# A change to a kernel

A Trainium2 kernel in Tile. Each change is traced through the code before it is run; then its result is given, and at the end why.

## The inputs

From the reference program:

~~~python
D_MODEL = 1024
BATCH = 1
SEQ = 1024
DEPTH = 1
GRID_W = 64
CTX_LEN = 256
HG_DK = 128
HG_WIDTH = D_MODEL // 2
HG_HEADS = HG_WIDTH // HG_DK
HG_CHUNK = 64
SC_WIDTH = D_MODEL // 4
SC_TAPS = 3
SG_WIDTH = D_MODEL // 4
SG_HEADS = 4
SG_HEAD_DIM = SG_WIDTH // SG_HEADS
SG_CHUNK = 128
MIX_WIDTH = HG_WIDTH + SC_WIDTH + SG_WIDTH
HG_STATE_COLS = 3 * HG_WIDTH
IN_COLS = 5 * HG_WIDTH + 3 * SC_WIDTH + 2 * SG_WIDTH
D_FF = 2816
N_MOD = 6
ALPHA = (2 * DEPTH) ** 0.25
BETA = (8 * DEPTH) ** -0.25
EPS = 1e-6
TINY = 1e-30
O_Q = 3 * HG_WIDTH
O_G = 4 * HG_WIDTH
O_SC = 5 * HG_WIDTH
O_SG = O_SC + 3 * SC_WIDTH
F32 = jnp.float32
_first_inputs = first_inputs
_narrow_inputs = first_inputs
D_RWKV = 512
HEAD_SIZE = 64
N_RWKV_HEADS = D_RWKV // HEAD_SIZE
D_CONV = D_MODEL - D_RWKV
CONV_WIDTH = 31
D_DECAY_LORA = 64
D_AAA_LORA = 64
D_GATE_LORA = 128
D_FF_2 = 4 * D_MODEL
RMS_EPS = 1e-6
GN_EPS = 64e-5
LN_EPS = 1e-5
D_IN = D_RWKV_IN + 2 * D_CONV
HEAD_DIM = 64
SB_HEADS = 8
def setup_inputs(seed=0):
    out = dict(first_inputs(seed))
    for name, value in second_inputs(seed + 1).items():
        if name != "x":
            out[name + "_2"] = value
    for name, value in third_inputs(seed + 2).items():
        if name != "x":
            out[name + "_3"] = value
    return out
def setup_inputs(seed=0):
    import zlib
    import numpy as np
    out = dict(_drawn_inputs(seed))
    spreads = {}
    factors = {'c_3': 3.293,
     'w_ada_3': 3.169,
     'b_ada_3': 8.0,
     'norm_g_3': 8.0,
     'w_in_3': 3.057,
     'sinks_3': 8.0,
     'w_out_3': 3.113,
     'final_g_3': 5.638}
    for name, (base, spread) in spreads.items():
        noise = np.random.default_rng([zlib.crc32(name.encode()), seed]).standard_normal(out[name].shape)
        drawn = base * np.exp(spread * noise) if base else spread * noise
        out[name] = jnp.asarray(drawn.astype(out[name].dtype))
    for name, factor in factors.items():
        out[name] = (out[name] * factor).astype(out[name].dtype)
    return out
~~~

## The kernel

This version passes the check below. Parts that the changes do not touch are left out, as marked.

~~~python
import math
from contextlib import ExitStack, nullcontext
import concourse.bass as bass
import concourse.tile as tile
from concourse import mybir
F32 = mybir.dt.float32
F32R = mybir.dt.float32r
I32 = mybir.dt.int32
ACT = mybir.ActivationFunctionType
ALU = mybir.AluOpType
AX = mybir.AxisListType
PSUM = bass.MemoryType.PSUM
DRAM = bass.MemoryType.DRAM
ALPHA = 2.0 ** 0.25
TINY = 1e-30
LN_EPS_1 = 1e-6
NPART = 8
# ... lines 18 to 25 stand in the diff
STICK = (2,) * 16
def f32(ap):
    return ap.bitcast(F32)
class Kern:
    def __init__(self, ctx, tc, a, out):
        self.ctx, self.tc, self.nc, self.a, self.out = ctx, tc, tc.nc, a, out
        self.raws = {}
        self.const = ctx.enter_context(tc.tile_pool(name="const", bufs=1, reuse_waits="tile"))
        self.wp = ctx.enter_context(tc.tile_pool(name="wp", bufs=1, reuse_waits="tile"))
# ... lines 35 to 51 left out
    def constants(self):
        nc, p = self.nc, self.const
        self.ident = p.tile([128, 128], F32, name="ident")
        nc.vector.memset(self.ident, 1.0)
        nc.gpsimd.affine_select(out=self.ident, in_=self.ident, pattern=[[1, 128]], base=0,
# ... lines 57 to 69 left out
    def columns(self, specs, pool, psum, tag):
        nc = self.nc
        total = sum(s.shape[0] for _, s in specs)
        cols = self.const.tile([128, total], F32, name=tag)
        res, base, at = {}, 0, 0
# ... lines 75 to 77 left out
        flat = [(s, i) for _, s in specs for i in range(s.shape[0])]
        while base < total:
# ... lines 80 to 89 left out
            ps = psum.tile([128, 512], F32, tag="sm", name="ps")
            nc.tensor.transpose(ps[:, :n], rows[:n, :], self.ident[:n, :n])
# ... lines 92 to 94 left out
    def anchor(self, engine=mybir.EngineType.PE):
# ... lines 96 to 104 left out
        pool, bufs = (self.hlp, 1) if self.hlc == 3 else (self.wp, 3)
# ... lines 106 to 120 left out
    def w_b(self, w, r0, nk, c0, n, scale=None, hl=None, low=None):
        raw = self.wp.tile([128, nk, n], F32, tag="raw", name="raw", bufs=2)
        self.nc.sync.dma_start(out=raw, in_=w[r0:r0 + 128 * nk, c0:c0 + n].rearrange("(k p) c -> p k c", p=128))
        if scale is not None:
            self.nc.gpsimd.tensor_tensor(out=raw, in0=raw, in1=scale[:, None, :].to_broadcast([128, nk, n]), op=ALU.mult)
# ... lines 126 to 129 left out
    def mm3(self, ps, terms, after=None):
# ... lines 131 to 137 left out
    def proj_a(self, ps, hl, xt, after=None):
        self.mm3(ps, [(hl[:, 0, k * 128:(k + 1) * 128], hl[:, 1, k * 128:(k + 1) * 128],
                       xt[k][:, 0], xt[k][:, 1]) for k in range(8)], after)
    def terms_b(self, xt, t, hls, nk, n, k0=0):
        r = []
        for i, hl in enumerate(hls):
            for j in range(nk):
                k = k0 + i * nk + j
                r.append((xt[k][:, 0, t * 128:(t + 1) * 128], xt[k][:, 1, t * 128:(t + 1) * 128],
                          hl[:, 0, j * n:(j + 1) * n], hl[:, 1, j * n:(j + 1) * n]))
        return r
    def power(self, out, x, scale, eps, n):
        nc = self.nc
        nc.gpsimd.tensor_scalar(out=out, in0=x, scalar1=scale, scalar2=eps, op0=ALU.mult, op1=ALU.add)
# ... lines 152 to 154 left out
        st = pool.tile([128, 2, 6], F32, tag="st", name="st", bufs=3)
# ... lines 156 to 169 left out
    def ln_apply_act(self, out, x, mv, pool):
# ... lines 171 to 174 left out
        nc.scalar.activation(out=out, in_=x, func=ACT.Identity, scale=mv[:, 1:2], bias=nb)
    def to_cm(self, tiles, kb, psum, n=4, tag="sm"):
        ps = psum.tile([128, 512], F32, tag=tag, name="tps")
        for t in range(n):
            self.nc.tensor.transpose(ps[:, t * 128:(t + 1) * 128], tiles[t][:, kb * 128:(kb + 1) * 128], self.ident)
        return ps
    def put(self, dst, src, scale, bias, tmp, low=None):
        nc = self.nc
        nc.vector.tensor_scalar(out=tmp, in0=src, scalar1=scale, scalar2=bias, op0=ALU.mult, op1=ALU.add)
# ... lines 184 to 189 left out
    def put_scaled(self, dst, ps, scale):
        nc = self.nc
        nc.scalar.activation(out=dst[:, 0], in_=ps, func=ACT.Identity, scale=scale)
        nc.vector.scalar_tensor_tensor(out=dst[:, 1], in0=ps, scalar=scale, in1=f32(dst[:, 0]),
                                       op0=ALU.mult, op1=ALU.subtract)
    def cond_columns(self, pool, psum):
# ... lines 196 to 202 left out
        ps = psum.tile([128, 512], F32, tag="sm", name="ps")
        nc.tensor.transpose(ps[:, :16], rows, self.ident[:16, :16])
        self.cc = self.const.tile([128, 2, 8], F32, name="cc")
        nc.vector.tensor_copy(self.cc, ps[:, :16].rearrange("p (s k) -> p s k", s=2))
    def ada_rows(self, pool, psum, beside):
        nc, a = self.nc, self.a
        mod = pool.tile([2, 2048], F32, name="mod")
        acc = [psum.tile([128, 512], F32, tag="mm", name="aps") for _ in range(4)]
        own = [pool.tile([128, 512], F32, name=f"own{i}") for i in range(2)]
# ... lines 212 to 215 left out
        for k in range(8):
            ws = [f32(x.tile([128, 2, 512], F32R, tag="xt", name="adaw")).rearrange("p x t -> p (x t)") for x in (self.xta, self.xtb)]
            for h in range(2):
                for c in ([slice(0, 512), slice(512, 1024)] if k == 0 else [slice(0, 1024)]):
                    nc.sync.dma_start(out=ws[h][:, c], in_=a["ada_w"][0, k * 128:(k + 1) * 128, h * 1024 + c.start:h * 1024 + c.stop])
            w = [ws[j // 2][:, j % 2 * 512:j % 2 * 512 + 512] for j in range(4)]
            for j in range(3):
                nc.tensor.matmul(acc[j][0:2, :], lhsT=self.cc[:, :, k], rhs=w[j], start=(k == 0), stop=(k == 7))
            for i in range(2):
                if k == 0:
                    nc.vector.tensor_scalar(out=own[i], in0=w[3], scalar1=self.cc[:, i, 0:1], scalar2=None, op0=ALU.mult)
                else:
                    nc.vector.scalar_tensor_tensor(out=own[i], in0=w[3], scalar=self.cc[:, i, k:k + 1], in1=own[i],
# ... lines 229 to 233 left out
        for i in range(2):
            nc.tensor.matmul(acc[3][0:2, :], lhsT=sel[:, i], rhs=own[i], start=(i == 0), stop=(i == 1))
        ps = psum.tile([128, 512], F32, tag="sm", name="ps")
        for j in range(4):
            c = slice(j * 512, (j + 1) * 512)
            nc.vector.tensor_tensor(out=mod[:, c], in0=acc[j][0:2, :], in1=mod[:, c], op=ALU.add)
            for i in range(4 * j, 4 * j + 4):
                nc.tensor.transpose(ps[:, 2 * i:2 * i + 2], mod[:, i * 128:(i + 1) * 128], self.ident[:2, :2])
# ... lines 242 to 244 left out
    def ada_rest(self, pool, wpool, psum):
        nc, a = self.nc, self.a
        self.mod34 = self.const.tile([128, 2, 8], F32, name="mod34")
        for m in (2, 3, 4, 5):
            for half in range(2):
                c0 = m * 1024 + half * 512
                acc = pool.tile([128, 512], F32, tag="aacc", name="aacc", bufs=2)
                for k in range(8):
# ... lines 253 to 256 left out
                    if k == 0:
                        nc.vector.tensor_scalar(out=acc, in0=w, scalar1=self.cc[:, 0, 0:1], scalar2=None, op0=ALU.mult)
                    else:
                        nc.vector.scalar_tensor_tensor(out=acc, in0=w, scalar=self.cc[:, 0, k:k + 1], in1=acc,
                                                       op0=ALU.mult, op1=ALU.add)
                yield
                ps = psum.tile([128, 512], F32, tag="sm", name="ps")
                if m in (2, 5):
                    g = wpool.tile([128, 2, 512], F32, tag="v", name="agate", bufs=4)[0:1, 0]
                    nc.sync.dma_start(out=g, in_=a["ada_b"][:, c0:c0 + 512])
                    nc.tensor.matmul(ps[0:1], lhsT=self.ones[:, 0:1], rhs=acc, start=True, stop=True)
                    nc.vector.tensor_tensor(out=g, in0=ps[0:1], in1=g, op=ALU.add)
                    nc.sync.dma_start(out=self.rowd[m // 5:m // 5 + 1, half * 512:(half + 1) * 512], in_=g)
                else:
                    for j in range(4):
                        nc.tensor.matmul(ps[:, j:j + 1], lhsT=acc[:, j * 128:(j + 1) * 128], rhs=self.ones[:, 0:1],
# ... lines 273 to 289 left out
    def norm_load(self, src, t0, n, pool, bufs, after=None):
        xh = []
        for t in range(t0, t0 + n):
# ... lines 293 to 297 left out
            xh.append(x)
        return xh
    def norm_cm(self, xh, pool, psum):
        res = []
        for kb in range(8):
# ... lines 303 to 305 left out
            res.append(x)
# ... lines 307 to 328 left out
    def gla_gates(self, ps, f, k, col):
        nc = self.nc
        nc.scalar.activation(out=f, in_=ps, func=ACT.Sigmoid)
        nc.scalar.activation(out=k, in_=ps, func=ACT.Sigmoid, scale=-1.0)
# ... lines 333 to 338 left out
    def gla_ctx(self, pool, spool, psum, xtc, vc):
        nc = self.nc
        w = self.a["w_in"][0]
        f = [pool.tile([128, 1024], F32, tag="g", name="cf") for _ in range(2)]
        k = [pool.tile([128, 1024], F32, tag="g", name="ck") for _ in range(2)]
        for d in range(2):
            for h in range(4):
                hl = self.w_a(w, 512 + d * 512 + h * 128, nc.vector if h else None)
                ps = psum.tile([128, 512], F32, tag="mm", name="mps")
                self.proj_a(ps[:, :256], hl, xtc)
                c = slice(h * 256, h * 256 + 256)
                self.gla_gates(ps[:, :256], f[d][:, c], k[d][:, c], None)
                self.gla_gates_end(f[d][:, c], k[d][:, c], d * 4 + h)
        t2 = [pool.tile([128, 512], F32, tag="tot2", name="tot2") for _ in range(2)]
        m, tf, tb, at = 1, f[0], f[1], 0
# ... lines 354 to 364 left out
        for d in range(2):
# ... lines 366 to 368 left out
            for c in range(2):
                ps = psum.tile([128, 512], F32, tag="sm", name="ps")
                for h in range(4):
                    j = h * 256 + c * 128
                    nc.tensor.transpose(ps[:, h * 128:(h + 1) * 128], k[d][:, j:j + 128], self.ident)
                nc.scalar.copy(kt[:, c], ps.rearrange("p (h k) -> p h k", h=4))
            pss = []
            for c in (first, second):
                ps = psum.tile([128, 512], F32, tag="sm", name="ps")
# ... lines 378 to 380 left out
                pss.append(ps)
# ... lines 382 to 385 left out
            s0.append(s)
        return s0
    def gla_project(self, h, pool, psum, xts, anchors):
        after = iter([a for a, n in zip(anchors, BESIDE) for _ in range(n)])
# ... lines 390 to 392 left out
        for d in range(2):
# ... lines 394 to 396 left out
            for hf in range(2):
                ps = psum.tile([128, 512], F32, tag="mm", name="mps")
                self.proj_a(ps, hl, xts[hf], after)
                c = slice(hf * 512, hf * 512 + 512)
# ... lines 401 to 407 left out
            ps = psum.tile([128, 512], F32, tag="mm", name="mps")
# ... lines 409 to 423 left out
            ps = psum.tile([128, 4, 128], F32, tag="sm", name="ps")
# ... lines 425 to 433 left out
        m, tf, tb, at = 1, f[0], f[1], 0
# ... lines 435 to 439 left out
                pss = [psum.tile([128, 4, 128], F32, tag="sm", name="ps") for _ in range(2)]
# ... lines 441 to 475 left out
        st = []
# ... lines 477 to 479 left out
                ps = psum.tile([128, 512], F32, tag="sm", name="ps")
# ... lines 481 to 489 left out
                ps = psum.tile([128, 4, 128], F32, tag="sm", name="ps")
# ... lines 491 to 504 left out
            ps = psum.tile([128, 4, 128], F32, tag="sm", name="ps")
# ... lines 506 to 529 left out
            ps = psum.tile([128, 512], F32, tag="mm", name="mps")
# ... lines 531 to 539 left out
            ps = psum.tile([128, 512], F32, tag="mm", name="mps")
# ... lines 541 to 545 left out
    def short_conv(self, i, xts, pool, psum, rest):
        nc = self.nc
        w = self.a["w_in"][0]
        cw = self.cols["sc_w"]
# ... lines 550 to 556 left out
            ps = psum.tile([128, 512], F32, tag="mm", name="mps")
# ... lines 558 to 562 left out
            ps = psum.tile([128, 512], F32, tag="mm", name="mps")
# ... lines 564 to 566 left out
        acc = pool.tile([128, 1024], F32, tag="g", name="acc")
# ... lines 568 to 574 left out
            ps = psum.tile([128, 512], F32, tag="mm", name="mps")
# ... lines 576 to 579 left out
    def spatial_values(self, xts, pool, psum, anchors):
# ... lines 581 to 585 left out
        bias = pool.tile([128, 2, 128], F32, name="sgbias")
# ... lines 587 to 591 left out
        ps = psum.tile([128, 512], F32, tag="sm", name="ps")
# ... lines 593 to 598 left out
        after = iter([a for a, n in zip(anchors, BESIDE) for _ in range(2 * n)])
# ... lines 600 to 602 left out
            ps = psum.tile([128, 512], F32, tag="mm", name="mps")
# ... lines 604 to 614 left out
        for y, x, st in parts:
# ... lines 616 to 619 left out
        for y, x, st in parts:
# ... lines 621 to 630 left out
                ps = psum.tile([128, 4, 128], F32, tag="sm", name="ps")
# ... lines 632 to 644 left out
    def mixers_1(self):
        nc, tc, a = self.nc, self.tc, self.a
        with ExitStack() as es:
# ... lines 648 to 702 left out
            gp = es.enter_context(tc.tile_pool(name="a_g", bufs=1, reuse_waits="tile"))
# ... lines 704 to 710 left out
            vh, wt, bias = self.spatial_values(xts, gp, psum, anchors)
# ... lines 712 to 718 left out
                    ps = psum.tile([128, 512], F32, tag="mm", name="mps")
# ... lines 720 to 741 left out
    def load_mixed(self, dst, k, c0, n, at=0):
# ... lines 743 to 748 left out
    def ffn_1(self, mts, psum, pes):
# ... lines 750 to 768 left out
                    ps = psum.tile([128, 512], F32, tag="mm", name="mps")
# ... lines 770 to 789 left out
        with ExitStack() as es:
# ... lines 791 to 796 left out
            cw, cb = self.cols["ffn_cw"], self.cols["ffn_cb"]
            hid = {}
            acts = {}
            def conv(j):
                pad = apad[j % 2]
                acc = p.tile([128, 16, 64], F32, tag="cacc", name="cacc", bufs=2)
                hl = self.w_a(up, j * 128)
                for hf in range(2):
                    ps = psum.tile([128, 8, 64], F32, tag="mm", name="mps")
                    self.proj_a(ps, hl, xts[hf])
                    nc.scalar.copy(pad[:, 1 + hf * 8:9 + hf * 8, 1:65], ps)
                    nc.scalar.activation(out=acc[:, hf * 8:hf * 8 + 8], in_=ps, func=ACT.Identity,
                                         scale=cw[:, 4 * 22 + j:4 * 22 + j + 1], bias=cb[:, j:j + 1])
                    if hf == 0:
                        yield
                for i in range(9):
                    if i != 4:
                        nc.vector.scalar_tensor_tensor(out=acc, in0=pad[:, i // 3:i // 3 + 16, i % 3:i % 3 + 64],
                                                       scalar=cw[:, i * 22 + j:i * 22 + j + 1], in1=acc,
                                                       op0=ALU.mult, op1=ALU.add)
                nc.scalar.activation(out=acc, in_=acc, func=ACT.Gelu)
                acts[j] = acc
            def gated(j):
                hl = self.w_a(up, 2816 + j * 128)
                acc = acts.pop(j).rearrange("p r c -> p (r c)")
                for hf in range(2):
                    ps = psum.tile([128, 512], F32, tag="mm", name="mps")
                    self.proj_a(ps, hl, xts[hf])
                    v = acc[:, hf * 512:hf * 512 + 512]
# ... lines 826 to 829 left out
            def down(g):
                for ch in range(2):
                    c = slice(ch * 512, ch * 512 + 512)
                    hl = self.w_b(a["ffn_down"][0], 256 * g, 2, ch * 512, 512, scale=gate[:, c])
                    for t in range(8):
                        ps = psum.tile([128, 512], F32, tag="sm", name="dps")
# ... lines 836 to 843 left out
            for _ in range(2):
# ... lines 845 to 847 left out
            for j in range(1, 22):
                if j + 1 < 22:
                    for _ in conv(j + 1):
# ... lines 851 to 858 left out
            rows = [self.xtb.tile([128, 2, 512], F32R, tag="xt", name="row") for _ in range(3)]
# ... lines 860 to 862 left out
            hls = [[self.w_b(a["ffn_down"][0], 256 * g, 2, ch * 512, 512, scale=gate[:, ch * 512:ch * 512 + 512])
                    for g in (9, 10)] for ch in range(2)]
            self.load_ahead(a["w_in_2"][0], (12 * 128, 13 * 128))
            for t in range(8):
                x = xs[t]
                for ch in range(2):
                    c = slice(ch * 512, ch * 512 + 512)
                    ps = psum.tile([128, 512], F32, tag="sm", name="dps")
                    hs = [hid[j, t // 4] for j in range(18, 22)]
                    self.mm3(ps, self.terms_b(hs, t % 4, hls[ch], 2, 512))
# ... lines 873 to 886 left out
    def open_half(self, hf, load=True, first=False):
# ... lines 888 to 890 left out
        xs = [xp.tile([128, 1024], F32, tag="x", name="x") for _ in range(4)]
# ... lines 892 to 901 left out
    def rms_cm(self, xs, hf, pool, psum, xts, put):
        nc = self.nc
        xh = []
        for t in range(4 * hf, 4 * hf + 4):
# ... lines 906 to 908 left out
            xh.append(y)
# ... lines 910 to 913 left out
    def rms_scale(self, x, junk, pool):
        r = self.rms_stat(x, junk, pool)
        self.nc.scalar.activation(out=x, in_=x, func=ACT.Copy, scale=r)
    def put_half_2(self, xs, hf, psum, dsts):
        for kb in range(8):
            dst = dsts[kb] if dsts else self.xtb.tile([128, 2, 512], F32R, tag="xt", name="xt")
            self.put_scaled(dst, self.to_cm(xs, kb, psum, tag="sm" if hf else "mm"), self.c2["norm_mix"][:, kb:kb + 1])
            if not dsts:
                self.nc.sync.dma_start(out=self.xt1d[kb * 128:(kb + 1) * 128, :], in_=f32(dst).rearrange("p x t -> p (x t)"))
    def rms_stat(self, x, junk, pool):
        nc = self.nc
        r = pool.tile([128, 1], F32, tag="rs", name="rs", bufs=4)
        nc.scalar.activation(out=junk, in_=x, func=ACT.Square, accum_out=r)
# ... lines 927 to 1009 left out
    def shift_mix(self, i, hf, xts, psum, out):
# ... lines 1011 to 1014 left out
        ps = psum.tile([128, 512], F32, tag="mm", name="mps")
        yield from self.parts(ps, hl, xts[hf])
        nc.scalar.activation(out=out, in_=ps, func=ACT.Copy, scale=mu1)
# ... lines 1018 to 1024 left out
    def rwkv_lora(self, hf, xts, pool, psum, res):
# ... lines 1026 to 1035 left out
        def two():
            yield from self.shift_mix(13, hf, xts, psum, second)
            nc.scalar.activation(out=res[1], in_=res[1], func=ACT.Tanh, scale=0.5)
# ... lines 1039 to 1047 left out
    def rwkv_pre(self, g2, q, rkv, tw, lw, pool, psum):
        nc, c2, m2 = self.nc, self.c2, self.m2
        s = slice(q * 256, q * 256 + 256)
        k, r, v = [x[:, :, s] for x in rkv]
        col = lambda n, b: c2[n][:, 2 * g2 + b:2 * g2 + b + 1]
        wcol = lambda b: slice((2 * g2 + b) * 128, (2 * g2 + b) * 128 + 128)
# ... lines 1054 to 1057 left out
        new = lambda: psum.tile([128, 2, 256], F32, tag="sm", name="ps")
        sq = e("sq")
        for b in range(2):
            nc.scalar.activation(out=sq[:, b], in_=k[:, b], func=ACT.Square, scale=col("k_k", b))
        ps = flat(new())
# ... lines 1063 to 1074 left out
        for b in range(2):
            nc.scalar.activation(out=sg[:, b], in_=psd[:, b], func=ACT.Tanh, bias=col("w0", b), scale=0.5)
# ... lines 1077 to 1083 left out
        nc.scalar.activation(out=gt[:, :, 1:65], in_=flat(sg).rearrange("p (c t) -> p c t", c=8), func=ACT.Exp, scale=-kap)
# ... lines 1085 to 1087 left out
        nc.scalar.activation(out=flat(gi), in_=flat(sg), func=ACT.Exp, scale=kap)
# ... lines 1089 to 1091 left out
        for b in range(2):
            nc.scalar.activation(out=a[:, b], in_=psa[:, b], func=ACT.Tanh, bias=col("a0", b), scale=0.5)
        ps = flat(new())
        for t in range(4):
            nc.tensor.transpose(ps[:, t * 128:(t + 1) * 128], flat(rb)[:, t * 128:(t + 1) * 128], self.ident)
# ... lines 1097 to 1102 left out
        for b in range(2):
            nc.scalar.activation(out=a1[:, b], in_=a[:, b], func=ACT.Identity, scale=col("k_a", b),
                                 bias=self.ka1[:, 2 * g2 + b:2 * g2 + b + 1])
# ... lines 1106 to 1122 left out
        for b in range(2):
            for h in range(2):
                hp = slice(h * 64, h * 64 + 64)
                ps = psum.tile([128, 4, 128], F32, tag="sm", name="ps")
                for c in range(4):
                    nc.tensor.matmul(ps[:, c], lhsT=bk4[hp, b, c, h:h + 2].rearrange("p x s -> p (x s)"),
                                     rhs=ar4[hp, b, c].rearrange("p x s -> p (x s)"), start=True, stop=True)
# ... lines 1130 to 1136 left out
        ps = flat(new()).rearrange("p (t d) -> p t d", t=4)
        for t in range(4):
            nc.tensor.transpose(ps[:, t], v[:, t // 2, t % 2 * 128:t % 2 * 128 + 128], self.ident)
# ... lines 1140 to 1146 left out
        for h in range(2):
            hp = slice(h * 64, h * 64 + 64)
            ps = flat(new()).rearrange("p (b c d) -> p b c d", b=2, c=4)
            for b in range(2):
                for c in range(4):
                    nc.tensor.transpose(ps[:, b, c], bk4[hp, b, c, h:h + 2].rearrange("p x s -> p (x s)"), self.ident[hp, hp])
            nc.scalar.copy(bkt[:, :, h], ps)
            yield
        ps = new()
        nc.tensor.matmul(flat(ps), lhsT=m2["b64"], rhs=flat(a1), start=True, stop=True)
# ... lines 1157 to 1161 left out
        ps = flat(new()).rearrange("p (b c d) -> p b c d", b=2, c=4)
        for b in range(2):
            for c in range(4):
                for h in range(2):
                    o = slice(64 - 64 * h, 128 - 64 * h)
                    nc.tensor.matmul(ps[h * 64:h * 64 + 64, b, c], lhsT=sa[o, b, h, c], rhs=uv[o, 4 * b + c, h], start=True, stop=True)
        w1 = pool.tile([128, 2, 4, 64], F32, tag="w1", name="w1", bufs=2)
        nc.scalar.copy(w1, ps)
        return ar4, sb, bkt, uv.rearrange("p (b c) x t -> p b c x t", b=2), yf, w1, gl, bon
    def rwkv_chain(self, st, z, pool, psum):
# ... lines 1172 to 1178 stand in the diff
            for b in range(2):
                for hp in hps:
                    nc.tensor.matmul(pc[hp, 0, b], lhsT=ar[hp, b, c, 0], rhs=z[hp, b], start=True, stop=True)
            yield
            rh = pool.tile([128, 2, 64], F32, tag="rh", name="rh", bufs=2)
            nc.vector.tensor_tensor(out=rh, in0=pc[:, 0], in1=w1[:, :, c], op=ALU.add)
            for b in range(2):
                for hp in hps:
                    nc.tensor.matmul(pc[hp, 1, b], lhsT=yf[hp, 4 * b + c], rhs=rh[hp, b], start=True, stop=True)
            yield
            nc.vector.tensor_copy(uv[0:64, :, c, 0], pc[0:64, 1])
            nc.scalar.copy(uv[64:128, :, c, 1], pc[64:128, 1])
            zg = pool.tile([128, 2, 64], F32, tag="zg", name="zg", bufs=1)
            nc.gpsimd.tensor_tensor(out=zg, in0=z, in1=glv[:, :, c:c + 1].to_broadcast([128, 2, 64]), op=ALU.mult)
            for b in range(2):
                for h, hp in enumerate(hps):
                    nc.tensor.matmul(pc[hp, 2, b], lhsT=bkt[:, b, h, c], rhs=uv[:, b, c, h], start=True, stop=True)
            yield
            zn = pool.tile([128, 2, 64], F32, tag="z", name="z", bufs=4)
            for b in range(2):
                nc.vector.scalar_tensor_tensor(out=zn[:, b], in0=pc[:, 2, b], scalar=glv[:, b, c:c + 1], in1=zg[:, b],
                                               op0=ALU.mult, op1=ALU.add)
            to = hps[c % 2]
            for b in range(2):
                for h, hp in enumerate(hps):
                    o = yp[h][to, c // 2, b]
                    nc.tensor.matmul(o, lhsT=ar[hp, b, c, 1], rhs=z[hp, b], start=True, stop=False)
                    nc.tensor.matmul(o, lhsT=sb[:, b, h, c], rhs=uv[:, b, c, h], start=False, stop=True)
            z = zn
            yield
        st = pool.tile([128, 2, 8], F32, tag="gnst", name="gnst", bufs=2)
        y = pool.tile([128, 8, 64], F32, tag="y", name="y", bufs=1)
        for i in range(8):
            nc.scalar.activation(out=y[:, i], in_=yp[i % 2][:, i // 4, i // 2 % 2], func=ACT.Copy, accum_out=st[:, 0, i:i + 1])
        yield
        return z, y, st
    def rwkv_post(self, g2, q, y, st, bon, sgd, lg, pool, psum):
        nc, c2 = self.nc, self.c2
        nc.gpsimd.tensor_scalar(out=st[:, 0], in0=st[:, 0], scalar1=-1.0 / 64, scalar2=1.0, op0=ALU.mult, op1=ALU.mult)
        junk = pool.tile([128, 64], F32, tag="t1", name="t1", bufs=1)
        for i in range(8):
# ... lines 1220 to 1228 stand in the diff
            p = 2 * g2 + b
            nc.tensor.matmul(gate[:, b], lhsT=lg[:, p * 128:p * 128 + 128], rhs=sgd[:, q * 256:q * 256 + 256],
                             start=True, stop=True)
        ps = psum.tile([128, 2, 2, 128], F32, tag="sm", name="ps")
        yv = y.rearrange("p (t b h) d -> p t b (h d)", t=2, b=2)
        for b in range(2):
            for t in range(2):
                nc.tensor.transpose(ps[:, b, t], yv[:, t, b], self.ident)
        yield
        o = pool.tile([128, 2, 256], F32, tag="mst", name="mst", bufs=1)
        for b in range(2):
            p = 2 * g2 + b
            nc.scalar.activation(out=o[:, b], in_=ps[:, b].rearrange("p t d -> p (t d)"), func=ACT.Identity,
                                 scale=c2["ln_g"][:, p:p + 1], bias=c2["ln_b"][:, p:p + 1])
        nc.gpsimd.tensor_tensor(out=o, in0=o, in1=bon, op=ALU.add)
        nc.vector.tensor_tensor(out=o, in0=o, in1=gate, op=ALU.mult)
        return o
    def chunk_inverse(self, sa, pool, psum):
        nc, m2 = self.nc, self.m2
        bc = lambda m: m[:, None, :].to_broadcast([128, 8, 32])
        tile = lambda tag: pool.tile([128, 8, 32], F32, tag=tag, name=tag, bufs=2)
        new = lambda: psum.tile([128, 512], F32, tag="sm", name="ps")[:, :256].rearrange("p (c j) -> p c j", c=8)
        x, y = tile("ix"), tile("iy")
        yf = self.yfs[0]
        self.yfs.reverse()
        qs = [slice(32 * q, 32 * q + 32) for q in range(4)]
# ... lines 1255 to 1287 left out
        ps = new()
# ... lines 1289 to 1296 left out
        ps = new()
# ... lines 1298 to 1305 left out
    def conv_project(self, i, hf, xts, pool, psum, accs, taps):
        nc = self.nc
        w = self.a["w_in_2"][0]
        cw, cb = self.c2["conv_w"], self.c2["conv_b"]
        keep = {}
        def one():
            hl = yield (w, 2304 + i * 128)
            h = keep[0] = pool.tile([128, 542], F32, tag="cvh", name="cvh", bufs=2)
            nc.gpsimd.tensor_copy(h[:, 0:30], self.halo[:, i])
            ps = psum.tile([128, 512], F32, tag="mm", name="mps")
            yield from self.parts(ps, hl, xts[hf])
            nc.scalar.activation(out=h[:, 30:542], in_=ps, func=ACT.Tanh, scale=0.5)
        def two():
            hl = yield (w, 1792 + i * 128)
            h = keep[0]
            v = h[:, 30:542]
            ps = psum.tile([128, 512], F32, tag="mm", name="mps")
            yield from self.parts(ps, hl, xts[hf])
            nc.vector.scalar_tensor_tensor(out=v, in0=v, scalar=1.0, in1=ps, op0=ALU.add, op1=ALU.mult)
            if hf == 0:
                nc.gpsimd.tensor_copy(self.halo[:, i], h[:, 512:542])
            acc = pool.tile([128, 512], F32, tag="cva", name="cva", bufs=4)
            nc.scalar.activation(out=acc, in_=h[:, 0:512], func=ACT.Identity, scale=cw[:, i:i + 1], bias=cb[:, i:i + 1])
            accs.append(acc)
            def other(j):
# ... lines 1331 to 1341 stand in the diff
        while taps:
            for _ in range(min(len(taps), 4)):
                taps.pop(0)()
            yield
        for t2 in range(2):
            ys = []
            for t in (2 * t2, 2 * t2 + 1):
                ps = psum.tile([128, 512], F32, tag="mm", name="ps")
                for i in range(4):
                    nc.tensor.transpose(ps[:, i * 128:(i + 1) * 128], accs[i][:, t * 128:(t + 1) * 128], self.ident)
# ... lines 1352 to 1358 left out
                ys.append(y)
            for i in range(4):
                ps = psum.tile([128, 512], F32, tag="mm", name="tps")[:, :256]
                for t in range(2):
                    nc.tensor.transpose(ps[:, t * 128:(t + 1) * 128], ys[t][:, i * 128:(i + 1) * 128], self.ident)
# ... lines 1364 to 1367 left out
                nc.scalar.activation(out=s, in_=ps, func=ACT.Tanh, scale=g, bias=b)
# ... lines 1369 to 1372 left out
    def mixers_2(self, xt0, psum, late, es):
# ... lines 1374 to 1382 left out
        zs, states, taps = [], {}, []
        accs, loras, projs = [[], []], [{}, {}], [{} for _ in range(4)]
# ... lines 1385 to 1403 left out
        def out_part(hf, c0):
# ... lines 1405 to 1411 left out
            for t in range(4):
                ps = psum.tile([128, 512], F32, tag="mm", name="mps")[:, :256]
# ... lines 1414 to 1434 left out
        def feed():
            ready, side, n = [], None, 0
            def ahead():
                if work:
                    g = work.pop(0)
                    if isinstance(g, tuple):
                        ready.append((g, None))
                        return ahead()
                    w = next(g)
                    ready.append((g, None if w is None else self.w_a(*w)))
            ahead()
            while ready:
                g, hl = ready.pop(0)
                if isinstance(g, tuple):
                    if g[0] == "beside":
                        side = g[1]
                    else:
                        for _ in side:
# ... lines 1453 to 1466 left out
        def more(n):
            for _ in range(n):
# ... lines 1469 to 1482 left out
        def drive(streams, parts, ntaps):
            total = sum(n for _, n in streams)
            done = [0] * len(streams)
            left = list(range(len(streams)))
            fed = tapped = 0
            while left:
                i = min(left, key=lambda i: (done[i] + 0.5) / streams[i][1])
                try:
                    with tc.high_priority(offset=0):
                        next(streams[i][0])
                    done[i] += 1
                except StopIteration:
                    left.remove(i)
                at = sum(done) / total if left else 1.0
                if fed < int(at * parts):
                    with tc.issue_after(self.anchor()):
                        while fed < int(at * parts):
                            more(1)
                            fed += 1
                tapped = min(tapped, 1.0) + ntaps / total
                while tapped >= 1.0 and taps:
                    taps.pop(0)()
                    tapped -= 1.0
# ... lines 1506 to 1512 stand in the diff
        nc.sync.dma_start(out=lw[0:64], in_=a["w_decay_up_2"][0])
        nc.sync.dma_start(out=lw[64:128], in_=a["w_aaa_up_2"][0])
        lg = lo.tile([128, 512], F32, name="lg")
        nc.sync.dma_start(out=lg, in_=a["w_gate_up_2"][0])
        self.gs = [lo.tile([128, 8, 65], F32, name="G")]
        self.yfs = [lo.tile([128, 8, 64], F32, name=f"yf{i}") for i in range(2)]
        for g in self.gs:
            nc.gpsimd.memset(g[:, :, 0:1], 1.0)
# ... lines 1521 to 1524 left out
        for g in range(2):
            z = r.tile([128, 2, 64], F32, tag="z", name="z", bufs=4)
            nc.gpsimd.memset(z, 0.0)
            zs.append(z)
        C = [self.conv_project(j % 4, j // 4, xts, cv, psum, accs[j // 4], taps) for j in range(8)]
        N = [self.conv_norm(accs[hf], taps, hf, store, cv, psum) for hf in range(2)]
# ... lines 1531 to 1535 left out
        drive([(pre(0), STEPS[1])], SLOTS[0] * NPART, TAPS)
        for u in range(8):
            s = [(chain_post(u), STEPS[0])]
            if u < 7:
                s.append((pre(u + 1), STEPS[1]))
            drive(s, SLOTS[u + 1] * NPART, TAPS)
        for _ in feeder:
# ... lines 1543 to 1546 left out
    def ffn_2(self, mts, xs):
# ... lines 1548 to 1550 left out
        psum = pes.enter_context(tc.tile_pool(name="f2_ps", bufs=1, space=PSUM, reuse_waits="tile"))
        psum = PoolTags(psum, {"mm": 4, "sm": 4})
        xs = self.open_half(0) + xs
        with ExitStack() as es:
# ... lines 1555 to 1558 left out
            hls = [self.w_b(a["w_out_2"][0], 256, 2, ch * 512, 512) for ch in range(2)]
            for t in range(4):
                for ch in range(2):
                    c = slice(ch * 512, ch * 512 + 512)
                    ps = psum.tile([128, 512], F32, tag="mm", name="mps")
                    self.mm3(ps, self.terms_b(mts[2:4], t, [hls[ch]], 2, 512))
# ... lines 1565 to 1567 left out
        with ExitStack() as es:
# ... lines 1569 to 1572 left out
            def up(j):
                hl = self.w_a(a["w_ff1_2"][0], j * 128)
                for hf in range(2):
                    ps = psum.tile([128, 512], F32, tag="mm", name="mps")
# ... lines 1577 to 1583 left out
            def down(g):
                for ch in range(2):
                    c = slice(ch * 512, ch * 512 + 512)
                    hl = self.w_b(a["w_ff2_2"][0], 256 * g, 2, ch * 512, 512)
                    for t in range(8):
                        ps = psum.tile([128, 512], F32, tag="sm", name="dps")
# ... lines 1590 to 1599 left out
            rows = [self.xtb.tile([128, 2, 512], F32R, tag="xt", name="row") for _ in range(2)]
            g, junk = [f32(r).rearrange("p x t -> p (x t)") for r in rows]
            nc.sync.dma_start(out=g, in_=a["norm_final_g_2"].unsqueeze(0).to_broadcast([128, 1024]))
            hls = [[self.w_b(a["w_ff2_2"][0], 256 * k, 2, ch * 512, 512,
                             hl=p.tile([128, 2, 1024], F32R, tag="hlx", name="hlx", bufs=2) if ch else None)
                    for k in (14, 15)] for ch in range(2)]
            self.load_ahead(a["w_in_3"][0], (0, 512))
            for t in range(8):
                x = xs[t]
                for ch in range(2):
                    c = slice(ch * 512, ch * 512 + 512)
                    ps = psum.tile([128, 512], F32, tag="sm", name="dps")
                    hs = [hid[j, t // 4] for j in range(28, 32)]
                    self.mm3(ps, self.terms_b(hs, t % 4, hls[ch], 2, 512))
# ... lines 1614 to 1618 left out
                if t == 3:
                    self.put_half_3(xs[:4], psum, xta, "mm", p)
            self.more_hl(None)
        def late(pool):
            xtb = self.new_xts((1,))[0]
            self.put_half_3(xs[4:], psum, xtb, "sm", pool)
# ... lines 1625 to 1632 left out
    def modulation_3(self, pool, psum):
# ... lines 1634 to 1643 left out
        for q in range(6):
            acc = pool.tile([128, 512], F32, tag="aacc", name="aacc", bufs=1)
            for k in range(8):
                w = pool.tile([128, 512], F32, tag="adar", name="adar", bufs=3)
                nc.sync.dma_start(out=w, in_=a["w_ada_3"][0, k * 128:(k + 1) * 128, q * 512:q * 512 + 512])
                if k == 0:
                    nc.vector.tensor_scalar(out=acc, in0=w, scalar1=sc[:, 0:1], scalar2=None, op0=ALU.mult)
                else:
                    nc.vector.scalar_tensor_tensor(out=acc, in0=w, scalar=sc[:, k:k + 1], in1=acc,
# ... lines 1653 to 1655 left out
            ps = psum.tile([128, 512], F32, tag="sm", name="ps")
            if q < 4:
                for j in range(4):
                    nc.tensor.matmul(ps[:, j:j + 1], lhsT=acc[:, j * 128:(j + 1) * 128], rhs=self.ones[:, 0:1],
                                     start=True, stop=True)
                nc.vector.tensor_tensor(out=mod[:, q * 4:q * 4 + 4], in0=ps[:, 0:4], in1=c3["b"][:, q * 4:q * 4 + 4], op=ALU.add)
            else:
                g = pool.tile([128, 512], F32, tag="adar", name="agate", bufs=3)[0:1]
                c = slice((q - 4) * 512, (q - 4) * 512 + 512)
                nc.sync.dma_start(out=g, in_=a["b_ada_3"][:, 2048 + c.start:2048 + c.stop])
                nc.tensor.matmul(ps[0:1], lhsT=self.ones[:, 0:1], rhs=acc, start=True, stop=True)
# ... lines 1667 to 1672 left out
    def stick_items(self, p, pool):
        nc, w = self.nc, self.a["w_in_3"][0]
        tile = lambda n: pool.tile([128, 1024], F32R, tag="qk", name=n, bufs=12)
        hs = (slice(0, 64), slice(64, 128))
# ... lines 1677 to 1697 left out
    def cols_3(self, items, xts, psum, halves=(0, 1), after=None):
        for hf in halves:
            for hl, put in items:
                ps = psum.tile([128, 512], F32, tag="mm", name="mps")
                self.proj_a(ps, hl, xts[hf], after)
                put(ps, slice(hf * 512, hf * 512 + 512))
    def stick_pair(self, p, ops, v, opool, pool, psum, store, anchors):
        nc = self.nc
        q, k, kl, sg = ops
        for b in range(8):
            if b % 4 == 0:
                yp = psum.tile([128, 4, 128], F32, tag="y", name="yp")
            n = (b + 1) * 128
            qb, d = slice(b * 128, b * 128 + 128), slice(b * 128, n)
            bes = []
            for h in range(2):
# ... lines 1714 to 1716 left out
                while s0 < n:
                    m = n - s0 if n - s0 <= 512 else 512 if n - s0 >= 768 else 384
                    s = slice(s0, s0 + m)
# ... lines 1720 to 1722 left out
                    nc.scalar.activation(out=om[:, s], in_=ps, func=ACT.Sigmoid, scale=-1.0)
# ... lines 1724 to 1733 left out
                bes.append(be)
            wts = []
            for be in bes:
                wt = pool.tile([128, 8, 128], F32, tag="wt", name="wt", bufs=3)
                for s0 in range(0, b + 1, 4):
                    m = min(4, b + 1 - s0)
                    ps = psum.tile([128, 4, 128], F32, tag="tp", name="tps")
                    for i in range(m):
                        nc.tensor.transpose(ps[:, i], be[:, (s0 + i) * 128:(s0 + i + 1) * 128], self.ident)
                    if s0 == 0:
                        anchors.append(self.anchor())
                    (nc.scalar.copy if s0 else nc.vector.tensor_copy)(wt[:, s0:s0 + m], ps[:, :m])
                wts.append(wt)
            for i in range(b + 1):
                for h in range(2):
                    hc = (2 * p + h) * 64
                    nc.tensor.matmul(yp[h * 64:h * 64 + 64, b % 4], lhsT=v[:, i, hc:hc + 64], rhs=wts[h][:, i],
                                     start=(i == 0), stop=(i == b))
            if b % 4 == 3:
                y = opool.tile([128, 512], F32, tag="yo", name="yo", bufs=2)
                c = slice((b // 4) * 512, (b // 4) * 512 + 512)
                nc.vector.tensor_tensor(out=y, in0=sg[:, c], in1=yp.rearrange("p b t -> p (b t)"), op=ALU.mult)
                store(p, b // 4, y)
    def window_setup(self, xts, pool, psum):
# ... lines 1758 to 1760 left out
        for hf in range(2):
            ps = psum.tile([128, 512], F32, tag="mm", name="mps")
            self.proj_a(ps, hl, xts[hf])
            c = slice(hf * 512, hf * 512 + 512)
# ... lines 1765 to 1772 left out
        for hf in range(2):
            ps = psum.tile([128, 512], F32, tag="mm", name="mps")
# ... lines 1775 to 1778 left out
            for t in range(4):
                nc.tensor.transpose(ps[:, t], cm[:, t * 128:(t + 1) * 128], self.ident)
# ... lines 1781 to 1790 left out
    def window_pair(self, p, xts, kk, vt, rel, sink, pool, psum, store, ready, anchors):
        nc = self.nc
        q = [pool.tile([128, 1024], F32R, tag="swq", name="swq", bufs=4) for _ in range(2)]
        hs = (slice(0, 64), slice(64, 128))
# ... lines 1795 to 1804 left out
        after = iter([a for a, n in zip(anchors, WIN) for _ in range(n)])
# ... lines 1806 to 1811 left out
        for b in range(8):
            if b % 4 == 0:
                yp = psum.tile([128, 4, 128], F32, tag="y", name="yp")
# ... lines 1815 to 1819 left out
            for h in range(2):
                ps = psum.tile([128, 512], F32, tag="z", name="zps")
                qb, ks = slice(b * 128, b * 128 + 128), slice(s0, s0 + n)
# ... lines 1823 to 1832 left out
            for h in range(2):
                nc.scalar.activation(out=pr[:, h, :n], in_=pr[:, h, :n], func=ACT.Exp, bias=st[:, 0, h:h + 1],
                                     accum_out=st[:, 2, h:h + 1])
# ... lines 1836 to 1841 left out
            for h in range(2):
                for i in range(nb):
                    nc.tensor.transpose(ps[:, h, i], pr[:, h, i * 128:(i + 1) * 128], self.ident)
            anchors.append(self.anchor())
            pt = pool.tile([128, 2, 2, 128], F32, tag="pt", name="pt", bufs=2)
            nc.scalar.copy(pt[:, :, :nb], ps[:, :, :nb])
            for i in range(nb):
                for h in range(2):
                    hp = slice(h * 64, h * 64 + 64)
                    nc.tensor.matmul(yp[hp, b % 4], lhsT=vt[:, s0 // 128 + i, g * 64:g * 64 + 64], rhs=pt[:, h, i],
                                     start=(i == 0), stop=(i == nb - 1))
            if b % 4 == 3:
                y = pool.tile([128, 512], F32, tag="yo", name="yo", bufs=2)
                c = slice((b // 4) * 512, (b // 4) * 512 + 512)
                nc.vector.tensor_tensor(out=y, in0=sg[:, c], in1=yp.rearrange("p b t -> p (b t)"), op=ALU.mult)
                store(4 + p, b // 4, y)
        return anchors
    def mixers_3(self, xta, psum, late):
# ... lines 1860 to 1872 left out
        with ExitStack() as es:
# ... lines 1874 to 1878 left out
            psum.bufs = {"mm": 2, "z": 3, "tp": 2, "y": 1}
# ... lines 1880 to 1886 left out
                ps = psum.tile([128, 512], F32, tag="mm", name="mps")
# ... lines 1888 to 1922 left out
                ps = psum.tile([128, 512], F32, tag="mm", name="mps")
# ... lines 1924 to 1948 left out
        self.pool, self.bufs = pool, bufs
    def tile(self, shape, dtype, tag=None, name=None, bufs=None):
        kw = {}
        if tag is not None:
            kw["tag"] = tag
        b = bufs if bufs is not None else self.bufs.get(tag, 1)
        return self.pool.tile(shape, dtype, name=name, bufs=b, **kw)
# ... lines 1956 to 1963 left out
def kernel(**inputs):
# ... lines 1965 to 1971 left out
    for name in _INS:
        a = _np.ascontiguousarray(inputs[name])
        arrays[f"in_{name}_dram"] = a
        aps[name] = nc.dram_tensor(f"in_{name}_dram", a.shape, _mybir.dt.from_np(a.dtype), kind="ExternalInput").ap()
# ... lines 1976 to 1982 left out
~~~

## The check

Each version is built for the chip and then run in the instruction-level simulator with its race detector on. The run must end, and the outputs must be finite and agree with the reference within bounds. A version can fail by a data race, a semaphore race, a deadlock, NaN or inf, wrong values, a read of memory that it has not written, or a refusal by the build. The simulator fills memory that was never written with NaN and refuses most reads of bytes that still belong to an earlier tile. Tile gives a tile its slot at its first write; tiles of one tag take their slots in the order in which the code first writes them, while other ready work may be reordered; a deadlock over slots is found when the kernel is built. The race detector takes semaphore waits and drains, with what follows from them, as order. Queue order serves between TensorE's matmuls and transposes, except in the row-tile case below; on another engine it does not order a compute instruction's write after an earlier compute instruction's read, whatever the distance. It also counts as data races, when nothing orders them, two engines on one PSUM bank and 32-partition quadrant, reads included; two matmuls from different row tiles of one tiling mode into one bank and quadrant; and two Pool instructions in which different Q7 cores both read or both write the same 16 partitions, the cores being counted from each operand's start partition. A wait on an engine's compute instruction covers its earlier compute instructions. Most reads of SBUF or PSUM bytes last written under another tensor's name are refused, padding included.

## Change 1, to the kernel above

~~~diff
--- before.py
+++ after.py
@@ -18,8 +18,8 @@
 SLOTS = (5, 5, 5, 6, 6, 6, 6, 5.5, 6.5)
 EARLY = 16
 STEPS = (20, 30)
-TAPS = 30
-OTHER = 14
+TAPS = 31
+OTHER = 10
 SIDE = 6
 BESIDE = (1, 4, 3, 3, 3, 3, 3, 3, 2, 2, 2, 2)
 WIN = (4, 4, 3, 3, 3, 3, 3, 3)
@@ -1172,7 +1172,8 @@
         nc = self.nc
         ar, sb, bkt, uv, yf, w1, gl, bon = st
         hps = [slice(0, 64), slice(64, 128)]
-        yp = [psum.tile([128, 2, 2, 64], F32, tag="y", name="yp") for _ in range(2)]
+        yp = psum.tile([128, 2, 2, 2, 64], F32, tag="y", name="yp")
+        yp = [yp[:, h] for h in range(2)]
         glv = gl.rearrange("p (b c) -> p b c", b=2)
         for c in range(4):
             pc = psum.tile([128, 3, 2, 64], F32, tag="ch", name="pc")
@@ -1220,9 +1221,9 @@
             nc.scalar.activation(out=junk, in_=y[:, i], func=ACT.Square, bias=st[:, 0, i:i + 1],
                                  accum_out=st[:, 1, i:i + 1])
         self.power(st[:, 1], st[:, 1], 1.0 / 64, 64e-5, 8)
+        nc.gpsimd.tensor_tensor(out=st[:, 0], in0=st[:, 0], in1=st[:, 1], op=ALU.mult)
         for i in range(8):
-            nc.vector.tensor_scalar(out=y[:, i], in0=y[:, i], scalar1=st[:, 0, i:i + 1], scalar2=st[:, 1, i:i + 1],
-                                    op0=ALU.add, op1=ALU.mult)
+            nc.scalar.activation(out=y[:, i], in_=y[:, i], func=ACT.Identity, scale=st[:, 1, i:i + 1], bias=st[:, 0, i:i + 1])
         yield
         gate = psum.tile([128, 2, 256], F32, tag="sm", name="ps")
         for b in range(2):
@@ -1331,11 +1332,19 @@
                 t = pool.tile([128, 512], F32, tag="cy", name="cp", bufs=2)
                 nc.scalar.activation(out=t, in_=h[:, j:j + 512], func=ACT.Copy, scale=cw[:, 4 * j + i:4 * j + i + 1])
                 nc.gpsimd.tensor_tensor(out=acc, in0=acc, in1=t, op=ALU.add)
-            for j in range(1, OTHER + 1):
-                taps.append(lambda j=j: other(j))
-            for j in range(OTHER + 1, 31):
-                taps.append(lambda j=j: nc.vector.scalar_tensor_tensor(
-                    out=acc, in0=h[:, j:j + 512], scalar=cw[:, 4 * j + i:4 * j + i + 1], in1=acc, op0=ALU.mult, op1=ALU.add))
+            def own(j):
+                x, c = h[:, j:j + 512], cw[:, 4 * j + i:4 * j + i + 1]
+                if 1 in keep:
+                    nc.vector.scalar_tensor_tensor(out=keep[1], in0=x, scalar=c, in1=keep[1], op0=ALU.mult, op1=ALU.add)
+                else:
+                    keep[1] = psum.tile([128, 512], F32, tag="cv", name="cvp")
+                    nc.vector.tensor_scalar(out=keep[1], in0=x, scalar1=c, scalar2=None, op0=ALU.mult)
+            done = 0
+            for j in range(1, 31):
+                mine = done < j * OTHER // 30
+                done += mine
+                taps.append(lambda f=other if mine else own, j=j: f(j))
+            taps.append(lambda: nc.vector.tensor_tensor(out=acc, in0=acc, in1=keep[1], op=ALU.add))
         return [one(), two()]
     def conv_norm(self, accs, taps, hf, store, pool, psum):
         nc, c2 = self.nc, self.c2
@@ -1506,7 +1515,7 @@
         more(EARLY)
         late(lambda: more(4 * NPART - EARLY))
         psum.pool = es.enter_context(tc.tile_pool(name="r_ps", bufs=1, space=PSUM, reuse_waits="tile"))
-        psum.bufs = {"mm": 2, "sm": 3, "ch": 1, "y": 2}
+        psum.bufs = {"mm": 2, "sm": 3, "ch": 1, "y": 1, "cv": 1}
         r = es.enter_context(tc.tile_pool(name="r_p", bufs=1, reuse_waits="tile"))
         cv = ces.enter_context(tc.tile_pool(name="cv_p", bufs=1, reuse_waits="tile"))
         lw = lo.tile([128, 512], F32, name="lw")
~~~

### Trace

1. The hunks, in order.
- Constants: `TAPS` 30 to 31 and `OTHER` 14 to 10. They affect the pacing in `drive` and the split of taps.
- `rwkv_chain`: the two `yp` tiles of `[128, 2, 2, 64]` become one PSUM tile `[128, 2, 2, 2, 64]` of tag "y", sliced as `yp[:, h]`.
- `rwkv_post`: a new Pool multiply writes `st[:, 0]`, and the normalisation moves from VectorE `tensor_scalar` to ScalarE `Identity`.
- `conv_project`: a new PSUM accumulator `keep[1]` of tag "cv" is written by VectorE, the taps are interleaved, and a final add goes into `acc`.
- `mixers_2`: `psum.bufs` now has "y": 1 and "cv": 1.

2. PSUM space. Before, the total was 2+3+1+2 = 8 banks. After, it is 2+3+1+1+1 = 8. The new `yp` holds 2·2·2·64 = 512 fp32, which is 2048 bytes, exactly one bank. `cvp` holds 512 fp32, also one bank. The pool fits, and both halves of `yp` now lie in the same bank: h=0 in columns 0-255 and h=1 in columns 256-511.

3. The writes to `yp`, run by hand. The lines are `to = hps[c % 2]`, `o = yp[h][to, c // 2, b]`, and then
`matmul(o, lhsT=ar[hp, b, c, 1], rhs=z[hp, b], start=True, stop=False)` followed by
`matmul(o, lhsT=sb[:, b, h, c], rhs=uv[:, b, c, h], start=False, stop=True)`.
For c=0, b=0, with `to` = partitions 0-63:
- M1, h=0: operands on partitions 0-63, K=64, row tile at 0, columns 0-63, start.
- M2, h=0: operands on all 128 partitions, K=128, columns 0-63.
- M3, h=1: operands on partitions 64-127, K=64, row tile at 64, columns 256-319, start.
- M4, h=1: K=128, columns 256-319.
For b=1, M5 (row tile 0, columns 64-127) and M7 (row tile 64, columns 320-383) follow in the same way. For c=1 the outputs go to partitions 64-127, columns 0-127 and 256-383. For c=3 they go to partitions 64-127, columns 128-255 and 384-511. On each trip both values of h write the same output partitions `to`.

4. Do the written-bits of the shared bank break an accumulation? The Trainium skill, PSUM — Partial Sum Buffer, states that a first matmul clears the bits of the whole bank on the written quadrants, not the data, and that matmuls complete in program order. M3 clears the bits only after M2 has closed the group of M1. M4 finds its columns set by M3 and adds. Every group is two adjacent matmuls, so no open group loses its bits, and the finished sums stay as data. The values are unaffected by this.

5. Do different row tiles now meet in one bank and quadrant? M1 runs on row tile 0 and M3 on row tile 64, both with K=64 and 64 output partitions, so they share one tiling mode. Both write quadrants 0 and 1 of the one bank on c=0. Before the change, h=0 and h=1 wrote two live tiles, and so two banks, which kept each row tile in a bank of its own. That separation is what the hunk removes. The same page of the Trainium skill states that different row tiles cannot access one bank at the same time, that software has to synchronise them, and that such a pair raises a collision error or yields wrong sums.

6. Does anything order M1 before M3? The inputs of M3 are `ar[hp, b, c, 1]` and `z[hp, b]`, both complete before the trip starts. Its output columns are disjoint from those of M1, so no data dependency links them, and Tile gives two TensorE instructions queue order only. M2 waits for the copies into `uv`, which follow the `pc[hp, 1, b]` matmuls. Those come before M1 in the queue, so that wait covers nothing of M1. The `zn` update on VectorE waits on `pc[:, 2, b]`, also earlier than M1, and M3 does not read `zn`. The only thing between M1 and M3 is M2 in the queue. The check takes waits and drains as order and states that queue order does not serve across row tiles. No printed line puts a wait between M1 and M3, so the pair is a bank conflict on the first trip of the first `rwkv_chain`, on every schedule. For comparison, `pc[hp, 0, b]` pairs row tile `hp` with output partitions `hp`, so its row tiles land in different quadrants, and `rwkv_pre` takes a fresh tile inside each `h` loop.

7. The reader of `yp`. `yp[i % 2][:, i // 4, i // 2 % 2]` for i=0 reads columns 0-63, for i=5 columns 384-447, for i=7 columns 448-511. All of them are written on both partition halves by c=0..3. ScalarE reads against TensorE writes within one tile are serialised by bank, and the single slot is released after the eight copies, before the next chain first writes it.

8. The normalisation. The old result was (y + m)·r with m = `st[:, 0]` = −mean and r = `st[:, 1]`. The new one sets `st[:, 0]` = m·r and computes y·r + m·r, which is equal up to rounding. The `Square` activations that take `st[:, 0]` as bias come earlier in the code and feed `self.power`, so the overwrite follows them. `st` is in SBUF, legal for Pool, and all operands start at partition 0, so each core keeps to its own 16 partitions.

9. The split of taps. With `OTHER` = 10, `j * 10 // 30` first reaches 1 at j=3, so `mine` is true at j = 3, 6, ..., 30, ten taps for `other` and twenty for `own`. The default arguments bind `f` and `j`. With tap 0 in the initial activation, all 31 taps are covered. The first `own`, j=1, writes all of `keep[1]` with `tensor_scalar`; later ones read one PSUM input, one SBUF input and an SBUF pointer scalar, and write fp32, which is legal. Only VectorE touches this bank. The list holds 31 entries per block, matching `TAPS`.

10. Can the single "cv" slot deadlock? `taps.pop(0)` is first in, first out, so the final add of one block is issued before the first `own` of the next. That add waits for the Pool adds into `acc`, which take ScalarE copies through the two "cy" slots and never depend on the next `cvp`. `conv_norm` drains `taps` before it reads `accs`. No cycle appears in the printed lines; the lines that order the work list are left out.

11. Weighing. Space, written-bits, normalisation, taps and slots all close. The one fault found is that of steps 5 and 6: matmuls from row tiles 0 and 64 write the same bank and quadrants with no wait between them. The remaining doubt is whether the full-height M2 between them is counted as order; by the stated rule it is not. The forecast is a data race in the form of a PSUM bank conflict in the first `rwkv_chain`.

Verdict before the run: it fails with a data race (chance of passing: 22 in 100).

### Result

The version failed with a data race.

~~~text
PsumBankConflict: PSUM bank conflict (core 0): PE WRITE(yp_11155) and the earlier PE WRITE(yp_11155) both use PSUM bank 6, partitions 0-31, and nothing orders them: the earlier instruction is PE instruction #7012 and engine PE is only synchronized with PE instructions through #6994. PSUM collision: two Tensor Engine matmuls from different row tiles (stationary operands at SBUF partitions 64 and 0, tiling mode 64x64) write the same PSUM bank quadrant (partitions 0-63 and 0-63) without ordering. The PE array runs different row tiles of one tiling mode concurrently; on trn2 this is NRT error 1004 (PSUM_COLLISION) at 4 or more fp32 columns per matmul and silently wrong sums at 1-2 columns.
Prior Instruction I-11243 :  PE Matmult out=[dt.float32@yp_11155_set+256:[[512, 64], [1, 64]]] in=[dt.float32@z_10316_set+8192:[[128, 64], [1, 64]], dt.float32@ar_10522_set+65600:[[1024, 64], [1, 64]]] start_tensor_calc=True stop_tensor_calc=False tile_size=(64, 64) tile_position=(64, 0) 
Current Instruction I-11245 :  PE Matmult out=[dt.float32@yp_11155_set+64:[[512, 64], [1, 64]]] in=[dt.float32@z_10316_set+64:[[128, 64], [1, 64]], dt.float32@ar_10522_set+576:[[1024, 64], [1, 64]]] start_tensor_calc=True stop_tensor_calc=False tile_size=(64, 64) tile_position=(0, 0) 
~~~

## Trying a fix

Steps 5 and 6 of the trace found this fault. The message's pair is M3 (I-11243, column offset 256, tile position (64, 0)) and M5 (I-11245, offset 64, position (0, 0)), both in trip c=0 on partitions 0-63 of bank 6. A repair must give each row tile its own quadrants.

~~~diff
--- before.py
+++ after.py
@@ -1173,6 +1173,5 @@
         ar, sb, bkt, uv, yf, w1, gl, bon = st
         hps = [slice(0, 64), slice(64, 128)]
-        yp = psum.tile([128, 2, 2, 2, 64], F32, tag="y", name="yp")
-        yp = [yp[:, h] for h in range(2)]
+        yp = psum.tile([128, 4, 2, 64], F32, tag="y", name="yp")
         glv = gl.rearrange("p (b c) -> p b c", b=2)
         for c in range(4):
@@ -1200,8 +1199,7 @@
                 nc.vector.scalar_tensor_tensor(out=zn[:, b], in0=pc[:, 2, b], scalar=glv[:, b, c:c + 1], in1=zg[:, b],
                                                op0=ALU.mult, op1=ALU.add)
-            to = hps[c % 2]
             for b in range(2):
                 for h, hp in enumerate(hps):
-                    o = yp[h][to, c // 2, b]
+                    o = yp[hp, c, b]
                     nc.tensor.matmul(o, lhsT=ar[hp, b, c, 1], rhs=z[hp, b], start=True, stop=False)
                     nc.tensor.matmul(o, lhsT=sb[:, b, h, c], rhs=uv[:, b, c, h], start=False, stop=True)
@@ -1211,5 +1209,5 @@
         y = pool.tile([128, 8, 64], F32, tag="y", name="y", bufs=1)
         for i in range(8):
-            nc.scalar.activation(out=y[:, i], in_=yp[i % 2][:, i // 4, i // 2 % 2], func=ACT.Copy, accum_out=st[:, 0, i:i + 1])
+            nc.scalar.activation(out=y[:, i], in_=yp[:, i // 2, i % 2], func=ACT.Copy, accum_out=st[:, 0, i:i + 1])
         yield
         return z, y, st
@@ -1231,9 +1229,9 @@
             nc.tensor.matmul(gate[:, b], lhsT=lg[:, p * 128:p * 128 + 128], rhs=sgd[:, q * 256:q * 256 + 256],
                              start=True, stop=True)
-        ps = psum.tile([128, 2, 2, 128], F32, tag="sm", name="ps")
-        yv = y.rearrange("p (t b h) d -> p t b (h d)", t=2, b=2)
+        ps = psum.tile([128, 2, 4, 64], F32, tag="sm", name="ps")
         for b in range(2):
-            for t in range(2):
-                nc.tensor.transpose(ps[:, b, t], yv[:, t, b], self.ident)
+            for c in range(4):
+                for hp in (slice(0, 64), slice(64, 128)):
+                    nc.tensor.matmul(ps[hp, b, c], lhsT=y[hp, 2 * c + b], rhs=self.ident[hp, hp], start=True, stop=True)
         yield
         o = pool.tile([128, 2, 256], F32, tag="mst", name="mst", bufs=1)
~~~

Of the K=64 matmuls, row tile 0 now writes only partitions 0-63 of `yp` and row tile 64 only 64-127, as in `pc`. The tile stays at 512 fp32, one bank. The statistics remain per partition and `i`. Sixteen identity matmuls, again `hp` to `hp`, restore the order (h d) by (c t) that `o` expects. Remaining risks are a left-out reader of `y` in the old layout and a later fault in the `cv` path that the first run never reached. Chance of passing: 83 in 100.

The patched version passed the check.

The run confirms that separating row tiles by quadrant cures the fault with all of the change kept; it was not run on a chip. Four transposes become sixteen matmuls. "A repair must give each row tile its own quadrants" is too strong: banks or a wait also serve. No message shows that the first run "never reached" `cv`.

## Why change 1 failed

The rule that decides the case stands in the Trainium skill, PSUM — Partial Sum Buffer, and in the message: matmuls from different row tiles of one tiling mode may not write one bank and quadrant without ordering. Before the change each h had its own `yp` tile, and so its own bank.

The trace in hindsight. Step 6 goes too far in calling M1 and M3 a conflict "on every schedule": the run reported a later pair, and ready work may be issued earlier than the code writes it, so a wait can cover M1. Its remark that `rwkv_pre` takes a fresh tile inside each `h` loop is also false: the loop over `sa` and `uv` writes one `ps` for both values of `h`, and there the quadrants `h * 64` keep the row tiles apart. Steps 5 and 6 decided it. The trace forecast M1 and M3; the message names the next such pair and does not say why M1 and M3 went unreported. The doubt of step 11 is settled as far as the queue kept the order of the code: the full-height M4 stands there between M3 and M5 and was not counted as order. Step 10 rested on the left-out work list; the patched version leaves the "cv" lines unchanged and passes.

To carry over. When PSUM tiles are merged into one bank to free a bank, list for each matmul into it the start partition and the height of its operands and the partitions of its output. Matmuls from different row tiles of one tiling mode must land in different quadrants or banks, or have a wait or an explicit drain between them.
